# A change to a kernel

A Trainium2 kernel in Tile. Each change is traced through the code before it is run; then its result is given, and at the end why.

## The inputs

From the reference program:

~~~python
D_MODEL = 1024
BATCH = 1
SEQ = 256
DEPTH = 2
GRID_W = 64
CTX_LEN = 256
D_MIX = D_MODEL
MIX_W = D_MIX // 4
EPS = 1e-6
GLA_HEADS = 4
GLA_DK = MIX_W // GLA_HEADS // 2
GLA_DV = MIX_W // GLA_HEADS
GLA_RANK = 16
GLA_GATE_NORM = 16.0
GLA_CHUNK = 16
RET_HEADS = 4
RET_DK = MIX_W // RET_HEADS
RET_DV = MIX_W // RET_HEADS
RET_CHUNK = 64
ROPE_BASE = 10000.0
S5_GROUP_CH = 16
S5_GROUPS = MIX_W // S5_GROUP_CH
S5_STATE = 64
DN_HEADS = 4
DN_DK = MIX_W // DN_HEADS
DN_DV = MIX_W // DN_HEADS
DN_CONV = 5
DN_CHUNK = 64
N_EXPERTS = 16
N_GROUPS = 4
EXPERTS_PER_GROUP = N_EXPERTS // N_GROUPS
TOP_K = 2
D_FF_EXPERT = D_MODEL // 2
N_MOD = 6
D_IN = sum(IN_SIZES)
F32 = jnp.float32
kernel_name = 'hybrid_dit_gla_ret_s5_gdn_moe'
~~~

The reference program's inputs, by name, type and shape:

~~~text
x: float32 [1, 256, 1024]
c: float32 [1, 1024]
ctx: float32 [1, 256, 1024]
c_ctx: float32 [1024]
w_ada: float32 [2, 1024, 6144]
b_ada: float32 [2, 6144]
norm_g: float32 [2, 2, 1024]
w_in: float32 [2, 1024, 3120]
w_out: float32 [2, 1024, 1024]
gla_gk_w: float32 [2, 2, 16, 128]
gla_gk_b: float32 [2, 2, 128]
ret_decay_logit: float32 [2, 2, 4]
s5_lambda_re: float32 [2, 2, 16, 64]
s5_lambda_im: float32 [2, 2, 16, 64]
s5_log_dt: float32 [2, 2, 16]
s5_b_re: float32 [2, 16, 64, 16]
s5_b_im: float32 [2, 16, 64, 16]
s5_c_re: float32 [2, 16, 16, 64]
s5_c_im: float32 [2, 16, 16, 64]
s5_d: float32 [2, 256]
s5_glu_w: float32 [2, 256, 256]
s5_glu_b: float32 [2, 256]
dn_conv_w: float32 [2, 5, 768]
dn_a_log: float32 [2, 2, 4]
dn_dt_bias: float32 [2, 2, 4]
router_w: float32 [1024, 16]
router_b: float32 [16]
moe_w_gate: float32 [2, 16, 1024, 512]
moe_w_up: float32 [2, 16, 1024, 512]
moe_w_down: float32 [2, 16, 512, 1024]
final_norm_g: float32 [1024]
~~~

## The kernel

This version passes the check below. Parts that the changes do not touch are left out, as marked.

~~~python
import numpy as np
import concourse.bass as bass
import concourse.tile as tile
from concourse import mybir
F32 = mybir.dt.float32
F32R = mybir.dt.float32r
BF16 = mybir.dt.bfloat16
I32 = mybir.dt.int32
AF = mybir.ActivationFunctionType
ALU = mybir.AluOpType
AX = mybir.AxisListType
PSUM = bass.MemoryType.PSUM
D = 1024
T = 512
LC = 256
EPS = 1e-6
FLOOR = -43.0
def shape_consts():
    c = {}
    p = np.arange(128)
    u, r = p[:, None], p[None, :]
    c["ident"] = (u == r).astype(np.float32)
# ... lines 23 to 68 left out
EARLY = ("ident", "eps", "ones", "pick")
class Consts:
    def __init__(self, nc, pool, src):
        self.nc, self.src, self.at = nc, src, {}
        blocks = self.blocks()
        widths = [sum(v.shape[1] for n, v in blocks.items() if (n in EARLY) == e) for e in (True, False)]
        self.t = [pool.tile([128, w], F32, name=f"consts{i}") for i, w in enumerate(widths)]
        at = [0, 0]
        for n, v in blocks.items():
            i = int(n not in EARLY)
            self.at[n] = (i, at[i], at[i] + v.shape[1])
            at[i] += v.shape[1]
    @staticmethod
    def blocks():
        b = shape_consts()
        return {n: b[n] for n in sorted(b, key=lambda n: n not in EARLY)}
    def load(self, i):
        a = self.t[0].shape[1]
        self.nc.sync.dma_start(self.t[i], self.src[:, a:] if i else self.src[:, :a])
    def __getitem__(self, k):
        i, a, b = self.at[k]
        return self.t[i][:, a:b]
    @staticmethod
    def array():
        return np.ascontiguousarray(np.concatenate(list(Consts.blocks().values()), axis=1).astype(np.float32))
class K:
    def __init__(self, tc, C, ps, u, sm, ring):
        self.tc, self.nc, self.C, self.ps, self.up, self.sm, self.rp = tc, tc.nc, C, ps, u, sm, ring
        self.eps = C["eps"]
        self.track = "a"
        self.cls, self.at, self.phase = 0, {}, 0
    def bank(self, name, track=None):
        t = track or self.track
        return self.ps.tile([128, 512], F32, name="ps_" + name, tag=t, bufs=BANKS[t])
    def u(self, name, n=1024, track=None):
        t = track or self.track
        return self.up.tile([128, 1024], F32, name=name, tag=t, bufs=TILES[t])[:, :n]
    def order(self, i):
        t = self.tc
        self.at[self.cls] = t.cur_priority
        self.cls = i = i + self.phase
        t.cur_priority = self.at.setdefault(i, 100000 * i)
    def ring(self, name="ring", which=0):
        return self.rp.tile([128, 2048], F32, name=name, tag=f"ring{which}", bufs=RINGS[which])
    def parts(self, src, name, track="w"):
        n = int(np.prod(src.shape[1:]))
        out = []
        for x in ("hi", "lo"):
            t = self.u(f"{name}_{x}", n, track).bitcast(F32R)[:src.shape[0]]
            if len(src.shape) == 3:
                t = t.rearrange("p (a n) -> p a n", a=src.shape[1])
            out.append(t)
        self.nc.scalar.activation(out[0], src, AF.Copy)
        self.nc.vector.tensor_tensor(out[1], src, out[0].bitcast(F32), ALU.subtract)
        return out
    def exp_ln(self):
        self.tc.keep_in_program_order(self.nc.scalar.preload_act_table_set("natural_log_exp_and_others"))
    def s(self, name, shape, bufs=1):
        return self.sm.tile(shape, F32, name=name, tag=name, bufs=bufs)
def sigmoid(nc, t):
    nc.scalar.activation(t, t, AF.Ln, bias=1.0)
    nc.scalar.activation(t, t, AF.Exp, scale=-1.0)
def gla(k, qT, kT, v, zT, gkw, t0):
    nc, C = k.nc, k.C
    nt = 4 - t0
    q0 = t0 * 128
    NQ = nt * 128
    la = k.u("gla_la").rearrange("p (t n) -> p t n", t=4)
    for half in range(2):
        lo = k.bank("gla")
# ... lines 139 to 165 left out
    S = [{}, {}]
# ... lines 167 to 170 left out
            nc.tensor.transpose(p[:, i * 128:(i + 1) * 128], ko[:, d, order[i]], C["ident"])
# ... lines 172 to 183 left out
    A = []
# ... lines 185 to 187 left out
    AD = k.u("gla_AD", 4 * nt * 32).rearrange("p (h t r) -> p h t r", h=4, t=nt)
# ... lines 189 to 220 left out
        xs = [level(lv) if lv > 1 else (qT, kT[:, q0:]) for lv in lvs]
# ... lines 222 to 267 left out
    return oT
def norm_gate(k, oT, gT, center=False):
    nc, C = k.nc, k.C
    n = oT.shape[-1]
# ... lines 272 to 289 left out
def ret(k, qT, kT, v, dlog, t0):
    nc, C = k.nc, k.C
    nt = 4 - t0
    NQ = nt * 128
# ... lines 294 to 319 left out
        pv = p.rearrange("p (a n) -> p a n", a=2)
        xs = x[:, :, o:o + 256]
# ... lines 322 to 327 left out
    for half in range(2):
# ... lines 329 to 333 left out
                nc.tensor.transpose(p[:, o:o + 128], kT[:, hp, tt * 128:(tt + 1) * 128], C["ident"])
        nc.scalar.activation(kr[:, 2 * half:2 * half + 2].rearrange("p t n -> p (t n)"), p, AF.Copy)
    S = [{}, {}]
# ... lines 337 to 357 left out
    A = []
# ... lines 359 to 396 left out
def tri_inverse(nc, N, G, X, P):
    def view(t, row, col, n, nr, ncol, step):
        return bass.AP(tensor=t.tensor, offset=t.offset + col * 32 + row,
                       ap=[list(t.ap[0]), [step, n], [32, ncol], [1, nr]])
    nc.vector.tensor_scalar(view(G, 1, 0, 16, 1, 1, 66), view(N, 1, 0, 16, 1, 1, 66), -1.0, None, op0=ALU.mult)
    for b in (2, 4, 8):
        nb = 16 // b
        step = 2 * b * 33
        C, A = view(N, b, 0, nb, b, b, step), view(G, 0, 0, nb, b, b, step)
        B, O = view(G, b, b, nb, b, b, step), view(G, b, 0, nb, b, b, step)
# ... lines 407 to 416 left out
    def dot(eng, out, left, right, nr, ncol, nk, scratch):
        pv = scratch[:, :ncol * nr * nk].rearrange("p (c r k) -> p c r k", c=ncol, r=nr)
        eng.tensor_tensor(pv, left.rearrange("p k r -> p r k")[:, None].to_broadcast([128, ncol, nr, nk]),
                          right[:, :, None].to_broadcast([128, ncol, nr, nk]), ALU.mult)
        if eng is nc.vector:
            eng.tensor_reduce(out, pv, op=ALU.add, axis=AX.X)
        else:
            while nk > 2:
                nk //= 2
                eng.tensor_tensor(pv[:, :, :, :nk], pv[:, :, :, :nk], pv[:, :, :, nk:2 * nk], ALU.add)
            eng.tensor_tensor(out, pv[:, :, :, 0], pv[:, :, :, 1], ALU.add)
# ... lines 428 to 434 left out
def dn(k, dram, xs, cw, gab, prm, t0):
    nc, C = k.nc, k.C
    nt = 4 - t0
    NQ = nt * 128
# ... lines 439 to 474 left out
    rows = []
    for y in (yk, yv):
        r = k.u("dn_rows")
        for half in range(2):
# ... lines 479 to 483 left out
                    nc.tensor.transpose(p[:, o:o + 128], y[:, hp, tt * 128:(tt + 1) * 128], C["ident"])
# ... lines 485 to 502 left out
    pv = p[:, :64].rearrange("p (a t n) -> p a t n", a=2, t=4)
# ... lines 504 to 511 left out
    be = k.s("dn_be", [128, 4, 8])
# ... lines 513 to 526 left out
        pv = p.rearrange("p (q r) -> p q r", q=16)
        nc.tensor.matmul(pv, C["ident"], C["dn_m" + fb][:, None].to_broadcast([128, 16, 32]), start=True, stop=False)
# ... lines 529 to 562 left out
    k.track = "a"
    N, G = k.u("dn_N"), k.u("dn_G")
# ... lines 565 to 567 left out
    X = k.u("dn_X", 512)
    P = [p[:, i:i + 1024] for p in (k.ring("dn_P", 1), k.ring("dn_P", 1)) for i in (0, 1024)]
# ... lines 570 to 587 left out
    wt, u0, KO = [], [], []
    ke = k.ring("dn_ke", 1)
    KE, KO0 = (ke[:, i:i + 1024].rearrange("p (t h n) -> p t h n", t=4, h=4) for i in (0, 1024))
    for d in range(2):
        f = slice(4 * d, 4 * d + 4)
        VB = vr if d else k.u("dn_VB").rearrange("p (t h n) -> p t h n", t=4, h=4)
        KO.append(kr if d else KO0)
        for out, src, fac, eng in ((KE, kr, eg[:, 0], nc.vector), (VB, vr, be, nc.gpsimd), (KO[d], kr, eg[:, 1], nc.gpsimd)):
# ... lines 596 to 606 left out
        for half in range(2):
# ... lines 608 to 650 left out
    for n in range(16):
        for d in range(2):
# ... lines 653 to 655 left out
            S = sbd[d][n % 2]
# ... lines 657 to 698 left out
    yield oT
def cmul(nc, eng, o, a, b, tmp, neg_im=False):
    eng.tensor_tensor(o[0], a[0], b[0], ALU.mult)
    eng.tensor_tensor(tmp, a[1], b[1], ALU.mult)
    eng.tensor_tensor(o[0], o[0], tmp, ALU.subtract)
    eng.tensor_tensor(o[1], a[0], b[1], ALU.mult)
    eng.tensor_tensor(tmp, a[1], b[0], ALU.mult)
    if neg_im:
        nc.vector.scalar_tensor_tensor(o[1], o[1], -1.0, tmp, op0=ALU.mult, op1=ALU.subtract)
    else:
        eng.tensor_tensor(o[1], o[1], tmp, ALU.add)
def s5_steps(k, lam):
# ... lines 711 to 713 left out
    def w(i):
        return sm[:, i]
    TWO_PI = 6.283185307179586
# ... lines 717 to 754 left out
    for _ in range(3):
# ... lines 756 to 763 left out
def s5(k, dram, dramk, st, get, bc, dskip, gw, gb, t0):
    nc, C = k.nc, k.C
# ... lines 766 to 770 left out
    k.track = "b"
# ... lines 772 to 778 left out
        hi = [pw[:, i, n:n + 1].to_broadcast([128, n, 16]) for i in range(2)]
# ... lines 780 to 783 left out
        pv = pw[:, i].rearrange("p n g -> p g n")
# ... lines 785 to 795 left out
    def spread(eng, name, h, src, a0, pp, neg):
        gs = slice(8 * h, 8 * h + 8)
        o = [k.u(name).rearrange("p (g t c) -> p g t c", g=8, t=8) for _ in range(2)]
        tm = k.u("s5_tm").rearrange("p (g t c) -> p g t c", g=8, t=8)
        cmul(nc, eng, o, [src[:, a0 + i, gs, None].to_broadcast([128, 8, 8, 16]) for i in range(2)],
             [pp[:, i, gs, :, None].to_broadcast([128, 8, 8, 16]) for i in range(2)], tm, neg_im=neg)
        return o
    def matrices(h):
        F = spread(e, "s5_F", h, bbv, 0, pin, False)
        inj = []
        for i in range(2):
            o = k.u("s5_inj")
            for q in range(2):
                p = k.bank("s5_inj")
                for g in range(4):
                    nc.tensor.transpose(p[:, g * 128:(g + 1) * 128], F[i][:, 4 * q + g].rearrange("p t c -> p (t c)"),
                                        C["ident"])
                nc.scalar.activation(o[:, q * 512:(q + 1) * 512], p, AF.Copy)
            inj.append(o.rearrange("p (g n) -> p g n", g=8))
        E = spread(v, "s5_E", h, bcv, 2, pout, True)
        kk = k.u("s5_kk", 480).rearrange("p (s l c) -> p s l c", s=2, l=15)
        pf, pb = ([k.bank("s5_kk")[:, :480].rearrange("p (s l c) -> p s l c", s=2, l=15) for _ in range(2)])
        for s in range(2):
            for q in range(4):
                g = 8 * h + 4 * s + q
                g8 = 4 * s + q
                qs = slice(32 * q, 32 * q + 16)
                for i in range(2):
                    nc.tensor.matmul(pf[qs, s, 8:15], bbv[f, i, g], E[i][f, g8, 0:7], start=i == 0, stop=i == 1)
# ... lines 825 to 828 left out
        for q in range(4):
            qs = slice(32 * q, 32 * q + 16)
            nc.scalar.activation(kk[qs, :, 7:], pf[qs, :, 7:], AF.Copy)
            nc.scalar.activation(kk[qs, :, :7], pb[qs, :, :7], AF.Copy)
            v.tensor_tensor(kk[qs, :, 7], kk[qs, :, 7], dskip[qs, 2 * h:2 * h + 2], ALU.add)
        dv = dramk[h].rearrange("c (s q) n -> q c s n", q=4)
        for q in range(4):
            nc.sync.dma_start(dv[q], kk[32 * q:32 * q + 16].rearrange("p s l c -> p s (l c)"))
        Tm = k.u("s5_T").rearrange("p (g n) -> p g n", g=8)
        for s in range(8):
            nc.sync.dma_start(Tm[16 * s:16 * s + 16], dramk[h][:, :, (7 - s) * 16:(15 - s) * 16])
        return inj, E, Tm
    M0 = matrices(0)
    W = [k.u("s5_W").rearrange("p (g n) -> p g n", g=16) for _ in range(2)]
    R = k.u("s5_R")
# ... lines 844 to 854 left out
    yield
    k.track = "b"
    su = get()
    d0 = dram[0].rearrange("(s c) (h g n) -> h s g c n", s=8, h=2, g=8)
    for h in range(2):
        for s in range(8):
            nc.sync.dma_start(d0[h, s], su[:, h, s])
    u = k.u("s5_u")
    nc.sync.dma_start(u, dram[0])
    u = u.rearrange("p (g n) -> p g n", g=16)
    y = None
    for h in range(2):
        inj, E, Tm = M0 if h == 0 else matrices(1)
        hs = slice(8 * h, 8 * h + 8)
        I = k.u("s5_I").rearrange("p (a g n) -> p a g n", a=2, g=8)
        for i in range(2):
# ... lines 871 to 883 left out
        v.tensor_tensor(I[:, 0], I[:, 0], t[:, 0], ALU.add)
        v.tensor_tensor(I[:, 1], I[:, 1], t[:, 1], ALU.subtract)
        for i in range(2):
            v.tensor_tensor_scan(t[:, i].rearrange("p g n -> p (g n)"), R[:, 512 * h:512 * h + 512],
# ... lines 888 to 891 left out
        e.tensor_tensor(t[:, 1], w[0], t[:, 1], ALU.mult)
        for i, op in ((0, ALU.subtract), (1, ALU.add)):
            v.tensor_tensor(w[i][f, :, 1:], t[f, i, :, :63], I[f, i, :, :63], op)
            x, y1, z1 = (a.rearrange("p g (e n) -> p g e n", e=2) for a in (w[i][b], t[b, i], I[b, i]))
# ... lines 896 to 902 left out
        pv = p[:, :8 * nch].rearrange("p (g n) -> p g n", g=8)
        for g in range(8):
            gg = 8 * h + g
            nc.tensor.matmul(pv[:, g], Tm[:, g], u[:, gg, c0:], start=True, stop=False)
            for i in range(2):
                nc.tensor.matmul(pv[:, g], E[i][:, g].rearrange("p t c -> p (t c)"), W[i][:, gg, c0:], start=False,
                                 stop=i == 1)
        nc.scalar.activation(y[:, hs], pv, AF.Copy)
    z = k.u("s5_z", 16 * nch).rearrange("p (g n) -> p g n", g=16)
    nc.scalar.activation(z, y, AF.Square)
    v.tensor_scalar(z, z, 0.044715, 1.0, op0=ALU.mult, op1=ALU.add)
    v.tensor_tensor(z, z, y, ALU.mult)
    g2 = 2.0 * float(np.sqrt(2.0 / np.pi))
    v.tensor_scalar(z, z, FLOOR / g2, None, op0=ALU.max)
    nc.scalar.activation(z, z, AF.Exp, scale=-g2)
    sigmoid(nc, z)
    e.tensor_tensor(y, y, z, ALU.mult)
    nc.sync.dma_start(dram[1][:, :16 * nch], y)
    yield
    k.track = "b"
    d1 = dram[1][:, :16 * nch].rearrange("(s c) (h g n) -> h s g c n", s=8, h=2, g=8)
    yt = k.u("s5_yt", 16 * nch).rearrange("p (h s n) -> p h s n", h=2, s=8)
    for h in range(2):
        for s in range(8):
            nc.sync.dma_start(yt[:, h, s], d1[h, s])
    gw = gw()
    n = 8 * nch
    out = k.u("s5_out", 2 * n).rearrange("p (a n) -> p a n", a=2)
    for o in range(2):
        p = k.bank("s5_glu")
        for h in range(2):
            nc.tensor.matmul(p[:, :n], gw[:, h, o * 128:(o + 1) * 128], yt[:, h].rearrange("p s n -> p (s n)"),
                             start=h == 0, stop=h == 1)
        x = k.u("s5_e", n)
        v.tensor_scalar(x, p[:, :n], gb[:, o:o + 1], FLOOR, op0=ALU.add, op1=ALU.max)
        nc.scalar.activation(x, x, AF.Exp, scale=-1.0)
        sigmoid(nc, x)
        v.tensor_tensor(out[:, o].rearrange("p (n s) -> p s n", s=8), yt[:, o], x.rearrange("p (s n) -> p s n", s=8),
                        ALU.mult)
    yield out
SECTIONS = dict(gq=(0, 128), gk=(128, 256), gv=(256, 512), gg=(512, 768), gz=(768, 800), rq=(800, 1056), rk=(1056, 1312),
                rv=(1312, 1568), rg=(1568, 1824), su=(1824, 2080), dq=(2080, 2336), dk=(2336, 2592), dv=(2592, 2848),
                dg=(2848, 3104), ab=(3104, 3120))
LOADS = (("dk",), ("dv",), ("dq",), ("gz", "ab"), ("gv",), ("gq", "gk"), ("su",), ("rk",), ("rq",), ("rv",), ("gg",), ("dg",),
         ("rg",))
CAPS = (128, 96)
PARTS = ((6, 6, 0), (6, 2, 0))
VIA = 15
KEPT = ("gz", "gv", "gqk", "rk", "rv", "rq", "gg", "dg", "rg")
def width(load):
    return sum(SECTIONS[n][1] - SECTIONS[n][0] for n in load)
def small_params(a):
    def per_part(x):
        x = np.asarray(x)
        return np.moveaxis(x.reshape(-1, 128), 1, 0)
    def everywhere(x):
        x = np.asarray(x).reshape(1, -1)
        return np.broadcast_to(x, (128, x.size))
    blocks = {}
    if a is None:
        z = np.zeros
        a = dict(b_ada=z((2, 6144)), norm_g=z((2, 2, 1024)), final_norm_g=z(1024), c=z((1, 1024)), c_ctx=z(1024),
                 s5_lambda_re=z((2, 2, 16, 64)), s5_lambda_im=z((2, 2, 16, 64)), s5_log_dt=z((2, 2, 16)),
                 s5_d=z((2, 256)), s5_glu_b=z((2, 256)), ret_decay_logit=z((2, 2, 4)), dn_dt_bias=z((2, 2, 4)),
                 dn_a_log=z((2, 2, 4)), dn_conv_w=z((2, 5, 768)), router_b=z(16), router_w=z((1024, 16)))
    blocks["b_ada"] = per_part(a["b_ada"])
    blocks["norm_g"] = per_part(a["norm_g"])
    blocks["final_g"] = per_part(a["final_norm_g"])
    blocks["c"] = np.concatenate([per_part(a["c"])[:, :, None], per_part(a["c_ctx"])[:, :, None]], 2).reshape(128, 16)
    lam = [np.asarray(a[n]).transpose(1, 3, 0, 2) for n in ("s5_lambda_re", "s5_lambda_im")]
    lam.append(np.repeat(np.asarray(a["s5_log_dt"]).transpose(1, 0, 2)[:, None], 64, 1))
    blocks["lam"] = np.stack(lam, 2).reshape(128, 96)
    for i in range(2):
        d = np.zeros((4, 32, 4, 16), np.float32)
        dd = np.asarray(a["s5_d"])[i].reshape(4, 4, 16)
        for c in range(16):
            d[:, c, :, c] = dd[:, :, c].T
        blocks[f"skip{i}"] = d.reshape(128, 64)
        blocks[f"glu_b{i}"] = per_part(np.asarray(a["s5_glu_b"])[i])
        dl = np.asarray(a["ret_decay_logit"])[i]
        blocks[f"ret{i}"] = np.concatenate(
            [everywhere(dl), np.repeat(dl.reshape(2, 2, 2).transpose(2, 0, 1).reshape(2, 4), 64, 0)], 1)
        blocks[f"dn{i}"] = np.concatenate([everywhere(np.asarray(a["dn_dt_bias"])[i]),
                                           everywhere(np.asarray(a["dn_a_log"])[i])], 1)
        blocks[f"cw{i}"] = np.asarray(a["dn_conv_w"])[i].T.reshape(6, 128, 5).transpose(1, 0, 2).reshape(128, 30)
    blocks["router_b"] = everywhere(a["router_b"])
    w = np.zeros((128, 8, 32), np.float32)
# ... lines 990 to 992 left out
def arrays(a):
# ... lines 994 to 999 left out
    w = a["w_in"].reshape(2, 8, 128, 3120)
    for j, load in enumerate(LOADS):
        cols = np.concatenate([w[..., SECTIONS[n][0]:SECTIONS[n][1]] for n in load], -1)
        out[f"w_in{j}"] = cols.transpose(0, 2, 1, 3).reshape(2, 128, -1)
# ... lines 1004 to 1006 left out
    d = a["moe_w_down"].reshape(32, 4, 128, 2, 512).transpose(0, 3, 2, 1, 4).reshape(32, 2, 128, 2048)
    out["w_moe"] = np.concatenate([g, u, d], 1)
    gk = np.zeros((2, 33, 256), np.float32)
    gk[:, :16, :128] = a["gla_gk_w"][:, 0]
# ... lines 1011 to 1014 left out
    for n in ("s5_b_re", "s5_b_im"):
        bc.append(np.tile(a[n].transpose(0, 2, 1, 3).reshape(2, 64, 256), (1, 2, 1)))
    for n in ("s5_c_re", "s5_c_im"):
        bc.append(np.tile(a[n].transpose(0, 3, 1, 2).reshape(2, 64, 256), (1, 2, 1)))
# ... lines 1019 to 1021 left out
def mods(k, P, sc, w, mod, layer, part):
    nc, C = k.nc, k.C
# ... lines 1024 to 1033 left out
    nc.vector.tensor_tensor(mod[:, 4 * part:4 * part + 4], q[:, :8].rearrange("p (a b) -> p a b", b=2),
                            P["b_ada"][:, o:o + 4][:, :, None].to_broadcast([128, 4, 2]), ALU.add)
def rstd(k, xT, lo, hi):
    nc, C = k.nc, k.C
    n = hi - lo
    p = k.bank("rstd")
    for r in range(4):
        sq = k.u("sq", 2 * n).rearrange("p (a n) -> p a n", a=2)
        nc.scalar.activation(sq, xT.t[r].rearrange("p (a n) -> p a n", a=2)[:, :, lo:hi], AF.Square)
        for e in range(2):
            j = 2 * (r % 2) + e
# ... lines 1045 to 1053 left out
class Rows:
    def __init__(self, k, name, n, track="w", dt=F32):
        self.n, self.per = n, 1024 // n
        self.t = [k.u(name, track=track).bitcast(dt) for _ in range(8 // self.per)]
    def __call__(self, i, a=0, b=None):
        o = (i % self.per) * self.n
        return self.t[i // self.per][:, o + a:o + (self.n if b is None else b)]
def modulate(k, xT, g, mod, shift, lo, parts):
    nc = k.nc
    n = T - lo
    A = k.s("mod_A", [128, 8, 2], bufs=2)
    nc.vector.scalar_tensor_tensor(A, mod[:, 8 * shift + 8:8 * shift + 16], 1.0, g[:, :, None].to_broadcast([128, 8, 2]),
                                   op0=ALU.add, op1=ALU.mult)
    r = rstd(k, xT, lo, T)
    out = [Rows(k, "h_hi", n, dt=F32R), Rows(k, "h_lo", n, dt=F32R)] if parts else Rows(k, "h2", n)
    for i in range(8):
        h = k.u("h", n) if parts else out(i)
        (nc.gpsimd if i % 2 else nc.vector).tensor_tensor(h, xT(i, lo), r, ALU.mult)
        for s in range(2):
            a, b = (0, LC) if s else (LC, T)
            if a >= lo:
                c = slice(a - lo, b - lo)
                if s:
                    nc.vector.tensor_scalar(h[:, c], h[:, c], A[:, i, s:s + 1], mod[:, 8 * shift + i, s:s + 1],
# ... lines 1078 to 1081 left out
        if parts:
            nc.scalar.activation(out[0](i), h, AF.Copy)
            nc.vector.tensor_tensor(out[1](i), h, out[0](i).bitcast(F32), ALU.subtract)
    return out
def product3(nc, p, x, w, i, n, step=512):
    m = p.shape[-1]
    for a, b in ((0, 0), (0, 1), (1, 0)):
        for o in range(0, m, step):
            c = slice(o, min(o + step, m))
            nc.tensor.matmul(p[:, c], x[a], w[b][:, c], start=i + a + b + o == 0, stop=i == n - 1 and a == 1,
                             skip_group_check=True)
def project(k, hT, w, load, t0, take, ready=()):
# ... lines 1094 to 1096 left out
    def parts(src):
        if ready:
            return ready.pop(0)
        k.order(0)
        q = k.parts(src, "wi")
        k.order(2)
        return q
    def done(*a):
        k.order(0)
        take(*a)
        k.order(2)
    if name in ("gv", "rv"):
        ws = []
# ... lines 1110 to 1137 left out
def mixers(k, I, P, S, modulated, load_w, between, layer):
    nc, C = k.nc, k.C
    t0 = 2 * layer
    NQ = T - t0 * 128
# ... lines 1142 to 1153 left out
                nc.tensor.transpose(p[:, t * 16:(t + 1) * 16], z[32:48, t * 128:(t + 1) * 128], C["ident"][32:48, 32:48])
# ... lines 1155 to 1177 left out
    def proj(name, w=None, ready=()):
        j = [name in load for load in LOADS].index(True)
        project(k, hT, load_w(j) if w is None else w, LOADS[j], t0, take, ready)
    def kept(name, n=1024):
        t = k.u("k_" + name, n)
        nc.sync.dma_start(t, keep[name][:, :n])
        return t
    def two(t):
        return t.rearrange("p (a n) -> p a n", a=2)
    def four(t):
        return t.rearrange("p (t n) -> p t n", t=4)
    def s5_in():
        return got["su"].rearrange("p (h s n) -> p h s n", h=2, s=8)
    def glu_w():
        gw = k.u("glu_w", 512)
        nc.sync.dma_start(gw, I["glu_w"][layer])
        return gw.rearrange("p (h n) -> p h n", h=2)
# ... lines 1195 to 1199 left out
    k.track = "b"
# ... lines 1201 to 1221 left out
    k.track = "a"
# ... lines 1223 to 1230 left out
    k.track = "b"
# ... lines 1232 to 1239 left out
    k.order(4)
    k.track = "a"
    o = ret(k, two(kept("rq", 2 * NQ)), two(kept("rk")), four(kept("rv")), P[f"ret{layer}"], t0)
    o_ret = norm_gate(k, o, two(kept("rg", 2 * NQ)), center=True)
    k.order(6)
    return [o_gla, o_ret, o_s5, o_dn]
def out_project(k, ws, mix, xT, mod, t0):
    nc = k.nc
    q0 = t0 * 128
    for m in range(8):
        o = (m % 2) * 128
        q = k.parts(ws[m // 2][:, :, o:o + 128], "wo", "a")
        p = k.bank("out_project", "ap"[m % 2])[:, :T - q0]
        for i in range(8):
# ... lines 1254 to 1259 left out
def route(k, h2, P, nt, cap):
    nc, C = k.nc, k.C
    v = nc.vector
    buf = k.u("rt")
    x, sel, ms, oh1, oh2, rank, t = (buf[:, i * 64:i * 64 + nt * 16].rearrange("p (t e) -> p t e", t=nt)
                                     for i in range(7))
    rsel, cwo, cw = (k.s(n, [128, 4, 16])[:, :nt] for n in ("rt_rsel", "rt_cwo", "rt_cw"))
    nc.gpsimd.memset(ms, -1e30)
    p = k.bank("route")
    pv = p[:, :nt * 16].rearrange("p (t e) -> p t e", t=nt)
    rw = P["router_w"].rearrange("p (i e) -> p i e", i=8)
    q = k.bank("route")[:, :nt * 128]
    for i in range(8):
        j = i % 4
        nc.tensor.matmul(q[32 * j:32 * j + 32], rw[:, i], h2(i), start=i < 4, stop=i >= 4)
    s = k.u("rt_q", nt * 128)
    nc.scalar.activation(s, q, AF.Copy)
    for tt in range(nt):
        nc.tensor.matmul(pv[:, tt], s[:, tt * 128:(tt + 1) * 128], C["pick16"], start=True, stop=True)
    v.tensor_scalar(x, pv, FLOOR, None, op0=ALU.max)
    nc.scalar.activation(x, x, AF.Exp, scale=-1.0)
    v.tensor_scalar(x, x, 1.0, None, op0=ALU.add)
    v.reciprocal(x, x)
    v.tensor_tensor(sel, x, P["router_b"][:, None].to_broadcast([128, nt, 16]), ALU.add)
    pr = buf[:, 512:512 + nt * 24].rearrange("p (t g e) -> p t g e", t=nt, g=4)
    sv = sel.rearrange("p t (g e) -> p t g e", g=4)
    for i, (l, r) in enumerate(((sv[..., 0:2], sv[..., 2:4]), (sv[..., 0::2], sv[..., 1::2]),
                                (sv[..., 0:2], sv[..., 3:1:-1]))):
        v.tensor_tensor(pr[..., 2 * i:2 * i + 2], l, r, ALU.add)
# ... lines 1289 to 1291 left out
    def first_max(o, src, w):
        n = src.shape[-1]
        mb = m[:, :, None].to_broadcast([128, nt, n])
        v.tensor_reduce(m, src, op=ALU.max, axis=AX.X)
        v.tensor_tensor(o, src, mb, ALU.is_equal)
        v.tensor_tensor(o, o, w[:, None].to_broadcast([128, nt, n]), ALU.mult)
        v.tensor_reduce(m, o, op=ALU.max, axis=AX.X)
        v.tensor_tensor(o, o, mb, ALU.is_equal)
    g1 = k.s("rt_g1", [128, 4, 4])[:, :nt]
    first_max(g1, g, C["desc16"][:, 12:])
# ... lines 1302 to 1307 left out
    pv = k.bank("route")[:, :(nt + 1) * 16].rearrange("p (t e) -> p t e", e=16)
    nc.tensor.matmul(pv[:, :nt], C["before"], t, start=True, stop=False, skip_group_check=True)
    for tt in range(1, nt + 1):
        nc.tensor.matmul(pv[:, tt:], C["ones"], t[:, :nt + 1 - tt], start=False, stop=tt == nt, skip_group_check=True)
    v.scalar_tensor_tensor(rsel, t, -1e4, pv[:, :nt], op0=ALU.mult, op1=ALU.add)
    mx = k.s("rt_mx", [128, 1])
    mxi = k.sm.tile([128, 1], I32, name="rt_mxi", tag="rt_mxi", bufs=2)
# ... lines 1315 to 1319 left out
    e = k.s("rt_e", [128, 2, 4])[:, :, :nt]
    for i, oh in enumerate((oh1, oh2)):
        for o, src in ((r, rank), (s, x), (e, C["asc16"][:, None].to_broadcast([128, nt, 16]))):
            v.tensor_tensor(t, oh, src, ALU.mult)
# ... lines 1324 to 1328 left out
    wm = k.s("rt_wm", [128, 2, 4], bufs=2)[:, :, :nt]
    v.tensor_tensor(cw, oh1, s[:, 0, :, None].to_broadcast([128, nt, 16]), ALU.mult)
    v.tensor_tensor(t, oh2, s[:, 1, :, None].to_broadcast([128, nt, 16]), ALU.mult)
    v.tensor_tensor(cw, cw, t, ALU.add)
    v.scalar_tensor_tensor(cwo, rank, float(cap), cw, op0=ALU.is_ge, op1=ALU.mult)
    v.tensor_scalar(ok, r, float(cap), None, op0=ALU.is_lt)
    v.tensor_tensor(wm, s, ok, ALU.mult)
    v.tensor_scalar(r, r, float(cap - 1), None, op0=ALU.min)
    v.scalar_tensor_tensor(r, e, float(cap), r, op0=ALU.mult, op1=ALU.add)
    v.tensor_scalar(r, r, float(VIA * cap - 1), None, op0=ALU.min)
    v.scalar_tensor_tensor(wm, e, float(VIA), wm, op0=ALU.is_lt, op1=ALU.mult)
    slot = k.sm.tile([128, 2, 4], I32, name="rt_slot", tag="rt_slot", bufs=2)
    v.tensor_copy(slot[:, :, :nt], r)
    return rsel, slot, wm, cwo, mxi, cw
def moe(k, I, P, S, h2, xT, mod, load_e, between, layer):
    nc, C = k.nc, k.C
    cap = CAPS[layer]
    nt = 4 - 2 * layer
    q0 = T - nt * 128
    k.track = "b"
    rsel, slot, wm, cwo, mxi, cw = route(k, h2, P, nt, cap)
    hi, lo = [], []
    for t in range(nt):
        a, b = k.u("h2_hi", track="a"), k.u("h2_lo", track="a")
        hi.append(a.bitcast(F32R))
        lo.append(b.bitcast(F32R))
        for half in range(2):
            p = k.bank("moe", "a")
            for i in range(4):
                nc.tensor.transpose(p[:, i * 128:(i + 1) * 128], h2(4 * half + i, t * 128, (t + 1) * 128), C["ident"])
            c = slice(512 * half, 512 * half + 512)
            nc.scalar.activation(hi[t][:, c], p, AF.Copy)
            nc.vector.tensor_tensor(lo[t][:, c], p, a[:, c], ALU.subtract)
    def add(acc, t):
        c = q0 + t * 128
        s = 1 if c < LC else 0
        for half in range(2):
            p = k.bank("moe")
            for i in range(4):
                o = 512 * half + 128 * i
                nc.tensor.transpose(p[:, i * 128:(i + 1) * 128], acc[:, o:o + 128], C["ident"])
            for i in range(4):
                m = 4 * half + i
                x = xT(m, c, c + 128)
                nc.vector.scalar_tensor_tensor(x, p[:, i * 128:(i + 1) * 128], mod[:, 40 + m, s:s + 1], x, op0=ALU.mult,
                                               op1=ALU.add)
    def split_into(hi, lo, src):
        nc.scalar.activation(hi, src, AF.Copy)
        nc.vector.tensor_tensor(lo, src, hi.bitcast(F32), ALU.subtract)
    def split(w):
        qs = [k.parts(w[:, 1024 * i:1024 * i + 1024], "w") for i in range(2)]
        return [[x[:, 512 * i:512 * i + 512] for x in q] for q in qs for i in range(2)]
    def product(p, xs, ws, first, last):
        n = len(ws)
        for i, ((xh, xl), (wh, wl)) in enumerate(zip(xs, ws)):
            nc.tensor.matmul(p, xh, wh, start=first and i == 0, stop=False)
            nc.tensor.matmul(p, xh, wl, start=False, stop=False)
            nc.tensor.matmul(p, xl, wh, start=False, stop=last and i == n - 1)
    def gather(e):
        sel = k.u("sel", nt * 128).bitcast(F32R).rearrange("p (t s) -> p t s", t=nt)[:, :, :cap]
        nc.vector.tensor_tensor(sel, C["iota"][:, None, :cap].to_broadcast([128, nt, cap]),
                                rsel[:, :, e:e + 1].to_broadcast([128, nt, cap]), ALU.is_equal)
        xr = k.u("xr")
        for half in range(2):
            d = slice(512 * half, 512 * half + 512)
            p = k.bank("gather", "a")
            for t in range(nt):
                nc.tensor.matmul(p[:cap], sel[:, t], hi[t][:, d], start=t == 0, stop=False)
                nc.tensor.matmul(p[:cap], sel[:, t], lo[t][:, d], start=False, stop=t == nt - 1)
            if half:
                nc.vector.tensor_copy(xr[:cap, d], p[:cap])
            else:
                nc.scalar.activation(xr[:cap, d], p[:cap], AF.Copy)
        x = [k.u("xe").rearrange("p (i s) -> p i s", i=8)[:, :, :cap] for _ in range(2)]
        for half in range(2):
            p = k.bank("gather", "a")
            pv = p[:, :4 * cap].rearrange("p (i s) -> p i s", i=4)
            for i in range(4):
                o = 512 * half + 128 * i
                nc.tensor.transpose(pv[:, i], xr[:cap, o:o + 128], C["ident"][:cap, :cap])
            i = slice(4 * half, 4 * half + 4)
            nc.scalar.activation(x[0][:, i].bitcast(F32R), pv, AF.Copy)
            nc.vector.tensor_tensor(x[1][:, i].bitcast(F32R), pv, x[0][:, i], ALU.subtract)
        if e >= VIA:
            s = k.u("back", nt * 128).rearrange("p (t s) -> p t s", t=nt)[:, :, :cap]
            nc.vector.tensor_tensor(s, sel, cw[:, :, e:e + 1].to_broadcast([128, nt, cap]), ALU.mult)
            p = k.bank("back", "a")
            for t in range(nt):
                nc.tensor.transpose(p[:cap, t * 128:(t + 1) * 128], s[:, t], C["ident"])
            b = k.u("backT", nt * 256).bitcast(F32R).rearrange("p (a n) -> p a n", a=2)[:cap]
            split_into(b[:, 0], b[:, 1], p[:cap, :nt * 128])
            back.append(b)
        return [(x[0][:, i].bitcast(F32R), x[1][:, i].bitcast(F32R)) for i in range(8)]
    def into(xs, e, j):
        p = k.bank("up", "p")[:cap]
        for half in range(2):
            product(p, xs[4 * half:4 * half + 4], split(weight(e, j + half)), half == 0, half == 1)
        return p
    def weight(e, i):
        return load_e(e, i) if e else first[i]
    first = [load_e(0, i) for i in range(6)]
    Y = S["Y"][layer]
    back, before, ys = [], [], []
    xs = gather(0)
    pg, pu = into(xs, 0, 0), into(xs, 0, 2)
    n = nc.values_load(mxi[:1], min_val=0, max_val=T)
    with k.tc.If(n > cap):
        NT = nt * 128
        acc = [k.u("ov_acc") for _ in range(nt)]
        for a in acc:
            nc.gpsimd.memset(a, 0.0)
        with k.tc.For_i(0, 16, 1) as e:
            def weights(i):
                src = I["w_moe"][bass.ds(e + 16 * layer, 1), i].rearrange("a p n -> p (a n)")
                ws = [k.u("ov_w", track="w") for _ in range(2)]
                for h in range(2):
                    nc.sync.dma_start(ws[h], src[:, 1024 * h:1024 * h + 1024])
                return [w[:, o:o + 512] for w in ws for o in (0, 512)]
            ws = [weights(0) + weights(1), weights(2) + weights(3)]
            act = []
            for f in range(4):
                og, ou = k.bank("moe"), k.bank("moe")
                for w, p in zip(ws, (og, ou)):
                    for i in range(8):
                        nc.tensor.matmul(p[:, :NT], w[i][:, f * 128:f * 128 + 128], h2(i), start=i == 0, stop=i == 7)
                if f % 2 == 0:
                    act.append(k.u("ov_act"))
                a = act[-1][:, (f % 2) * NT:(f % 2 + 1) * NT]
                nc.scalar.activation(a, og[:, :NT], AF.Silu)
                nc.vector.tensor_tensor(a, a, ou[:, :NT], ALU.mult)
            for half in range(2):
                ws = weights(4 + half)
                for t in range(nt):
                    p = k.bank("moe")
                    for f in range(4):
                        o = (f % 2) * NT + t * 128
                        nc.tensor.matmul(p, act[f // 2][:, o:o + 128], ws[f], start=f == 0, stop=f == 3)
                    c = slice(512 * half, 512 * half + 512)
                    nc.vector.scalar_tensor_tensor(acc[t][:, c], p, cwo[:, t, 0:1], acc[t][:, c], op0=ALU.mult,
                                                   op1=ALU.add)
            tmp = k.s("ov_tmp", [128, 4, 16])[:, :nt]
            nc.vector.tensor_copy(tmp[:, :, :15], cwo[:, :, 1:])
            nc.vector.tensor_copy(cwo[:, :, :15], tmp[:, :, :15])
        for t in range(nt):
            add(acc[t], t)
    for e in range(16):
        if e:
            pu = into(xs, e, 2)
        act = k.u("act", 512)
        nc.scalar.activation(act[:cap], pg, AF.Silu)
        if e == 15:
            k.exp_ln()
        nc.vector.tensor_tensor(act[:cap], act[:cap], pu, ALU.mult)
        if e < 15:
            xs = gather(e + 1)
        p = k.bank("actT", "b")
        for f in range(4):
            nc.tensor.transpose(p[:, f * cap:(f + 1) * cap], act[:cap, f * 128:(f + 1) * 128], C["ident"][:cap, :cap])
        aT = k.u("actT").rearrange("p (a n) -> p a n", a=2)[:, :, :4 * cap]
        nc.scalar.activation(aT[:, 0].bitcast(F32R), p[:, :4 * cap], AF.Copy)
        nc.vector.tensor_tensor(aT[:, 1].bitcast(F32R), p[:, :4 * cap], aT[:, 0], ALU.subtract)
        ar = aT.bitcast(F32R)
        acts = [(ar[:, 0, f * cap:(f + 1) * cap], ar[:, 1, f * cap:(f + 1) * cap]) for f in range(4)]
        if e < 15:
            pg = into(xs, e + 1, 0)
        y = k.u("y")
        if e >= VIA:
            ys.append([x.bitcast(F32R)[:cap] for x in (y, k.u("y"))])
        for half in range(2):
            p = k.bank("down", "a")
            product(p[:cap], acts, split(weight(e, 4 + half)), True, True)
            c = slice(512 * half, 512 * half + 512)
            o = y[:cap, c]
            if e >= VIA:
                split_into(ys[-1][0][:, c], ys[-1][1][:, c], p[:cap])
            elif half:
                nc.vector.tensor_copy(o, p[:cap])
            else:
                nc.scalar.activation(o, p[:cap], AF.Copy)
        if e < VIA:
            nc.scalar.dma_start(Y[e * cap:(e + 1) * cap], y[:cap])
        if e == 15:
            k.order(7)
            between(PARTS[layer][2], True)
            k.order(6)
        if e == VIA - 1:
            for t in range(nt):
                ya, yb = k.u("ya", track="a"), k.u("yb", track="a")
                for i, o in ((0, ya), (1, yb)):
                    nc.gpsimd.indirect_dma_start(out=o, out_offset=None, in_=Y[:VIA * cap],
                                                 in_offset=bass.IndirectOffsetOnAxis(ap=slot[:, i, t:t + 1], axis=0))
                nc.scalar.activation(ya, ya, AF.Copy, scale=wm[:, 0, t:t + 1])
                nc.vector.scalar_tensor_tensor(ya, yb, wm[:, 1, t:t + 1], ya, op0=ALU.mult, op1=ALU.add)
                before.append(ya)
    ps = [k.bank("last", "aaaabbpp"[m])[:, :nt * 128] for m in range(8)]
    for m, p in enumerate(ps):
        for i in range(16 - VIA):
            for n, (u, w) in enumerate(((0, 0), (0, 1), (1, 0))):
                nc.tensor.matmul(p, ys[i][u][:, m * 128:(m + 1) * 128], back[i][:, w], start=i == 0 and n == 0, stop=False,
                                 skip_group_check=True)
    for t in range(nt):
        for m, p in enumerate(ps):
            nc.tensor.matmul(p[:, t * 128:(t + 1) * 128], before[t][:, m * 128:(m + 1) * 128], C["ident"], start=False,
                             stop=True, skip_group_check=True)
    for s in (1, 0):
        a, b = (0, LC) if s else (LC, T)
        if a >= q0:
            for m, p in enumerate(ps):
                x = xT(m, a, b)
                nc.vector.scalar_tensor_tensor(x, p[:, a - q0:b - q0], mod[:, 40 + m, s:s + 1], x, op0=ALU.mult,
                                               op1=ALU.add)
def trunk(tc, I, out):
    nc = tc.nc
    from contextlib import ExitStack
    with ExitStack() as st:
        pool = lambda n, b, **kw: st.enter_context(tc.tile_pool(name=n, bufs=b, **kw))
        pp, ring, u, sm = pool("pp", 1), pool("ring", 1), pool("u", 1), pool("sm", 1)
        ps, dr = pool("ps", 1, space=PSUM), pool("dr", 1, space=bass.MemoryType.DRAM)
        nc.scalar.preload_act_table_set("natural_log_exp_and_others")
        shapes = {n: x.shape[1] for n, x in small_params(None).items()}
        P, o = {}, 0
        pt = pp.tile([128, sum(shapes.values())], F32, name="params")
        nc.sync.dma_start(pt, I["params"])
        for n, w in shapes.items():
            P[n] = pt[:, o:o + w]
            o += w
        C = Consts(nc, pp, I["consts"])
        C.load(0)
        k = K(tc, C, ps, u, sm, ring)
        def load(src, n=2048, which=0):
            w = k.ring(which=which)
            nc.sync.dma_start(w[:, :n], src)
            return w
        def rows(src):
            x = Rows(k, "xT", T, "b")
            for i, t in enumerate(x.t):
                nc.sync.dma_start(t, src[:, 1024 * i:1024 * i + 1024])
            return x
        xT = rows(I["xT"])
        mod = [pp.tile([128, 48, 2], F32, name=f"mod{i}") for i in range(2)]
        S = dict(dram=[dr.tile([128, 1024], F32, name=f"scratch{i}") for i in range(4)],
                 dram5=[dr.tile([16, 8, 240], F32, name=f"scratch5{i}") for i in range(2)],
                 xT=dr.tile([128, 4096], F32, name="xT_kept"),
                 keep=[{n: dr.tile([128, 1024], F32, name=f"keep_{n}{i}") for n in KEPT} for i in range(2)],
                 Y=[dr.tile([VIA * CAPS[i], 1024], F32, name=f"Y{i}") for i in range(2)])
        S["s5"] = s5_steps(k, P["lam"].rearrange("p (a g) -> p a g", a=3))
        sc = pp.tile([128, 8, 32], F32, name="sc")
# ... lines 1576 to 1581 left out
        nc.vector.tensor_tensor(sc[:, :, :2], cv.rearrange("p (i s) -> p i s", s=2), cs.rearrange("p (i s) -> p i s", s=2),
                                ALU.mult)
        assert 4 + sum(map(sum, PARTS)) == 24
        todo = [(i, j) for i in range(2) for j in range(12)]
        def condition(first=False, both=False):
            i, j = todo.pop(0)
            src = [I["w_ada"][12 * i + j, h] for h in range(2)]
            if first and j == 3:
                w = [[k.u("w_ada", track="w") for _ in range(2)] for _ in src]
                for ts, x in zip(w, src):
                    for a, t in enumerate(ts):
                        nc.sync.dma_start(t, x[:, 1024 * a:1024 * a + 1024])
                w = [[t[:, o:o + 512] for t in ts for o in (0, 512)] for ts in w]
            else:
                w = [load(x, which=h * (first or both)) for h, x in enumerate(src)]
                w = [[t[:, 512 * i:512 * i + 512] for i in range(4)] for t in w]
            mods(k, P, sc, w, mod[i], i, j)
        for _ in range(4):
            condition(True)
        for layer in range(2):
# ... lines 1602 to 1604 left out
            def load_w(j):
                n = 8 * width(LOADS[j])
                return load(I[f"w_in{j}"][layer], n)[:, :n].rearrange("p (i n) -> p i n", i=8)
            def between(n, both=False):
                for _ in range(n):
                    condition(both=both)
            def modulated():
                k.track = "a"
                return modulate(k, xT, g[:, layer, 0], mod[layer], 0, 0, True)
            if layer:
                for i, t in enumerate(xT.t):
                    nc.sync.dma_start(S["xT"][:, 1024 * i:1024 * i + 1024], t)
            mix = mixers(k, I, P, S, modulated, load_w, between, layer)
            ws = [load(I["w_out"][4 * layer + i], which=i % 2).rearrange("p (i n) -> p i n", i=8) for i in range(4)]
            xT = rows(S["xT"] if layer else I["xT"])
            out_project(k, ws, mix, xT, mod[layer], t0)
            k.order(7)
            between(PARTS[layer][1], True)
            k.order(6)
            k.track = "a"
            h2 = modulate(k, xT, g[:, layer, 1], mod[layer], 3, t0 * 128, False)
            moe(k, I, P, S, h2, xT, mod[layer], lambda e, i: load(I["w_moe"][16 * layer + e, i], which=i % 2),
                between, layer)
        k.track = "b"
        r = rstd(k, xT, LC, T)
        for h in range(2):
# ... lines 1631 to 1635 left out
TILES = dict(a=8, b=12, w=12)
BANKS = dict(a=4, b=2, p=2)
RINGS = (3, 3)
def build(nc, shapes):
    I = {n: nc.dram_tensor("in_" + n, list(s), F32, kind="ExternalInput").ap() for n, s in shapes.items()}
    out = nc.dram_tensor("out", [128, 2048], F32, kind="ExternalOutput").ap()
    with tile.TileContext(nc, schedule_with_timeline_sim=True) as tc:
        trunk(tc, I, out)
def kernel(**inputs):
    import concourse.bacc as bacc
    from concourse.bass_utils import run_bass_kernel_spmd
    arr = arrays(inputs)
    nc = bacc.Bacc("TRN2", target_bir_lowering=False, num_devices=1)
    build(nc, {n: x.shape for n, x in arr.items()})
    r = run_bass_kernel_spmd(nc, [{"in_" + n: x for n, x in arr.items()}], core_ids=[0])
    o = r.results[0]["out"]
    return np.ascontiguousarray(o.reshape(128, 8, 256).transpose(2, 1, 0).reshape(1, 256, 1024))
~~~

## The check

Each version is built for the chip and then run in the instruction-level simulator with its race detector on. The run must end, and the outputs must be finite and agree with the reference within bounds. A version can fail by a data race, a semaphore race, a deadlock, NaN or inf, wrong values, a read of memory that it has not written, or a refusal by the build. The simulator fills memory that was never written with NaN and refuses most reads of bytes that still belong to an earlier tile. Tile gives a tile its slot at its first write; tiles of one tag take their slots in the order in which the code first writes them, while other ready work may be reordered; a deadlock over slots is found when the kernel is built.

## Change 1, to the kernel above

~~~diff
--- before.py
+++ after.py
@@ -948,6 +948,7 @@
 CAPS = (128, 96)
 PARTS = ((6, 6, 0), (6, 2, 0))
 VIA = 15
+XTAGS = (("w", "b"), ("a", "b"))
 KEPT = ("gz", "gv", "gqk", "rk", "rv", "rq", "gg", "dg", "rg")
 def width(load):
     return sum(SECTIONS[n][1] - SECTIONS[n][0] for n in load)
@@ -1385,40 +1386,37 @@
             nc.tensor.matmul(p, xh, wl, start=False, stop=False)
             nc.tensor.matmul(p, xl, wh, start=False, stop=last and i == n - 1)
     def gather(e):
-        sel = k.u("sel", nt * 128).bitcast(F32R).rearrange("p (t s) -> p t s", t=nt)[:, :, :cap]
-        nc.vector.tensor_tensor(sel, C["iota"][:, None, :cap].to_broadcast([128, nt, cap]),
-                                rsel[:, :, e:e + 1].to_broadcast([128, nt, cap]), ALU.is_equal)
-        xr = k.u("xr")
-        for half in range(2):
-            d = slice(512 * half, 512 * half + 512)
-            p = k.bank("gather", "a")
-            for t in range(nt):
-                nc.tensor.matmul(p[:cap], sel[:, t], hi[t][:, d], start=t == 0, stop=False)
-                nc.tensor.matmul(p[:cap], sel[:, t], lo[t][:, d], start=False, stop=t == nt - 1)
-            if half:
-                nc.vector.tensor_copy(xr[:cap, d], p[:cap])
+        sel = k.u("sel", 2 * nt * cap).bitcast(F32R).rearrange("p (t g s) -> p t g s", t=nt, g=2)
+        nc.vector.tensor_tensor(sel, C["iota"][:, None, None, :cap].to_broadcast([128, nt, 2, cap]),
+                                rsel[:, :, e:e + 2, None].to_broadcast([128, nt, 2, cap]), ALU.is_equal)
+        n = 2 * cap
+        xs = [k.u("xe", 4 * n, track=XTAGS[layer][e // 2 % 2]).bitcast(F32R) for _ in range(4)]
+        out = [[], []]
+        for m in range(8):
+            p = k.bank("gather", "a")[:, :2 * n]
+            for i, rows in enumerate((hi, lo)):
+                for t in range(nt):
+                    nc.tensor.matmul(p[:, i * n:(i + 1) * n], rows[t][:, m * 128:(m + 1) * 128],
+                                     sel[:, t].rearrange("p g s -> p (g s)"), start=t == 0, stop=t == nt - 1)
+            x = xs[m // 2][:, m % 2 * 2 * n:(m % 2 + 1) * 2 * n]
+            if m % 2:
+                nc.scalar.activation(x, p, AF.Copy)
             else:
-                nc.scalar.activation(xr[:cap, d], p[:cap], AF.Copy)
-        x = [k.u("xe").rearrange("p (i s) -> p i s", i=8)[:, :, :cap] for _ in range(2)]
-        for half in range(2):
-            p = k.bank("gather", "a")
-            pv = p[:, :4 * cap].rearrange("p (i s) -> p i s", i=4)
-            for i in range(4):
-                o = 512 * half + 128 * i
-                nc.tensor.transpose(pv[:, i], xr[:cap, o:o + 128], C["ident"][:cap, :cap])
-            i = slice(4 * half, 4 * half + 4)
-            nc.scalar.activation(x[0][:, i].bitcast(F32R), pv, AF.Copy)
-            nc.vector.tensor_tensor(x[1][:, i].bitcast(F32R), pv, x[0][:, i], ALU.subtract)
-        if e >= VIA:
+                nc.vector.tensor_copy(x, p)
+            for g in range(2):
+                out[g].append((x[:, g * cap:(g + 1) * cap], x[:, n + g * cap:n + (g + 1) * cap]))
+        for g in range(2):
+            if e + g < VIA:
+                continue
             s = k.u("back", nt * 128).rearrange("p (t s) -> p t s", t=nt)[:, :, :cap]
-            nc.vector.tensor_tensor(s, sel, cw[:, :, e:e + 1].to_broadcast([128, nt, cap]), ALU.mult)
+            nc.vector.tensor_tensor(s, sel[:, :, g], cw[:, :, e + g:e + g + 1].to_broadcast([128, nt, cap]), ALU.mult)
             p = k.bank("back", "a")
             for t in range(nt):
                 nc.tensor.transpose(p[:cap, t * 128:(t + 1) * 128], s[:, t], C["ident"])
             b = k.u("backT", nt * 256).bitcast(F32R).rearrange("p (a n) -> p a n", a=2)[:cap]
             split_into(b[:, 0], b[:, 1], p[:cap, :nt * 128])
             back.append(b)
-        return [(x[0][:, i].bitcast(F32R), x[1][:, i].bitcast(F32R)) for i in range(8)]
+        return out
     def into(xs, e, j):
         p = k.bank("up", "p")[:cap]
         for half in range(2):
@@ -1426,11 +1424,10 @@
         return p
     def weight(e, i):
         return load_e(e, i) if e else first[i]
-    first = [load_e(0, i) for i in range(6)]
     Y = S["Y"][layer]
     back, before, ys = [], [], []
-    xs = gather(0)
-    pg, pu = into(xs, 0, 0), into(xs, 0, 2)
+    xs, after = gather(0)
+    first = [load_e(0, i) for i in range(6)]
     n = nc.values_load(mxi[:1], min_val=0, max_val=T)
     with k.tc.If(n > cap):
         NT = nt * 128
@@ -1471,16 +1468,17 @@
             nc.vector.tensor_copy(cwo[:, :, :15], tmp[:, :, :15])
         for t in range(nt):
             add(acc[t], t)
+    pg = into(xs, 0, 0)
     for e in range(16):
-        if e:
-            pu = into(xs, e, 2)
+        pu = into(xs, e, 2)
         act = k.u("act", 512)
         nc.scalar.activation(act[:cap], pg, AF.Silu)
         if e == 15:
             k.exp_ln()
         nc.vector.tensor_tensor(act[:cap], act[:cap], pu, ALU.mult)
-        if e < 15:
-            xs = gather(e + 1)
+        xs = after
+        if e % 2 and e < 15:
+            xs, after = gather(e + 1)
         p = k.bank("actT", "b")
         for f in range(4):
             nc.tensor.transpose(p[:, f * cap:(f + 1) * cap], act[:cap, f * 128:(f + 1) * 128], C["ident"][:cap, :cap])
~~~

### Trace

1. The hunks, in diff order.
- `XTAGS = (("w", "b"), ("a", "b"))` is new: a tag per layer and pair parity.
- `gather` now serves two experts. `sel` holds `2 * nt * cap` columns in tag b. Four `xe` tiles take the tag from `XTAGS`, and `xr` and its transposes are gone. `hi`/`lo` become the stationary operand, PSUM comes from bank tag a, and two lists are returned.
- The `back` block loops over g with index `e + g`.
- `first = [load_e(0, i) ...]` moves behind `gather(0)`.
- `pg, pu = into(xs, 0, 0), into(xs, 0, 2)` leaves its place before `If`. `pg = into(xs, 0, 0)` now stands after it, and `pu` is formed in every trip.
- In the expert loop, `xs = after` runs each trip, and `gather(e + 1)` runs only for odd e below 15.

2. Shapes of `sel`. Layer 0 has nt=4, cap=128, so 2·4·128 = 1024 columns, exactly one tile. Layer 1 has nt=2, cap=96, so 384. The slice `rsel[:, :, e:e + 2, None]` has e = 0, 2, ..., 14, and its last end is 16 of 16. The inputs and output have three free dimensions, as `dot` also uses. The indices close.

3. Shapes of `xe` and of the bank. n is 256 or 192. `k.u("xe", 4 * n)` is 1024 or 768 columns, and `p` is 512 or 384 fp32, within a 2 KiB bank. For m=0, x covers 0:512 of xs[0]; for m=1, 512:1024; for m=7, the upper half of xs[3]. Each block holds hi g0, hi g1, lo g0, lo g1. `x[:, g * cap:...]` and `x[:, n + g * cap:...]` pick those out, so the pair (xh, xl) is right.

4. Are two groups in one bank a fault? For i=0 the group runs t=0..3 over columns 0:n with start at t=0 and stop at t=3, and ends before i=1 starts. The second start clears the bank's written-bits, not its data (the Trainium skill, PSUM page), and nothing accumulates into columns 0:n afterwards. The groups are sequential, not interleaved, so the sums stand.

5. Values. `out[d, slot] = sum over tokens of hi[token, d] * sel[token, slot]` is the transposed gather. A one-hot column picks one already split F32R value, so hi and lo arrive without another split. `product` takes xh as [128, cap] stationary, as before. Values close.

6. The expert rotation. Before the loop, xs = expert 0 and after = expert 1. At e=0, `xs = after` gives expert 1, and `pg = into(xs, 1, 0)` uses it; at e=1 `pu = into(xs, 1, 2)` matches. At e=1, gather(2) gives experts 2 and 3, and pg for expert 2 uses the first. At e=13, gather(14) gives 14 and 15; at e=14 xs = 15. At e=15 xs is set but not used. `pu` for e=0 reads xs of expert 0 before the reassignment. Correct.

7. `back`. Only gather(14) with g=1 reaches 15, so one entry is appended, and cw is indexed at 15. The final loop over `16 - VIA` = 1 reads `back[0]`. This closes.

8. Slots of tag a in layer 0. hi and lo take 2·4 = 8 of 8, so `xe` cannot go there; the tags are w and b. In layer 1, hi and lo take 4 and `xe` 4, giving 8 of 8. `ya`/`yb` come at e=14, after gather(14), the last reader of hi and lo. No lack appears there.

9. Slots of tag b at the overflow block, layer 0. xT is `Rows(k, "xT", T, "b")`: n=512, per=2, 4 tiles, which `add` updates. `ov_acc` takes 4 and `ov_act` 2, so 10 of 12. `sel` and `rt` have their last readers before this block. Tag b fits.

10. Slots of tag w at the same block. `modulate(..., False)` ends in `Rows(k, "h2", n)`, and `Rows.__init__` has `track="w"`. With n=512 it makes 8 // 2 = 4 tiles in w. The overflow matmuls read `h2(i)` inside `For_i`, so these 4 stay live through it. `ws = [weights(0) + weights(1), weights(2) + weights(3)]` makes two tiles `ov_w` per call, 8 in w. In the old code that is 4 + 8 = 12, equal to `TILES["w"]`, because splits made before the `If` had been read out and `xe` lay in b.

11. Are the 8 `ov_w` tiles really live together? f=0 reads all of ws[0] for `og` and all of ws[1] for `ou`. Each of the 4 trips over f reads all 8 again, through f=3. `og`, `ou` use bank tag b with 2 banks, first written in code order og0, ou0, og1, so og1 cannot pass ou0, which needs ws[1]. Thus no `ov_w` tile of ws[0] can be finished before ws[1] is loaded. All 8 are needed at once.

12. What does the new `xe` add? For layer 0, e=0 the tag is `XTAGS[0][0]` = "w", so four `xe` tiles are written by gather(0) before the `If`. Their readers are `into(xs, 0, ...)`, now after the `If`, and, for expert 1's halves of the same tiles, `into(xs, 1, ...)` later still. Demand in w is 4 h2 + 4 xe + 8 ov_w = 16 against 12.

13. Can reordering rescue it? The `xe` tiles come before `ov_w` in tag w and so get slots first. Their readers need `split` parts, which `k.parts(..., "w")` also takes from w and which are first written after the `ov_w` tiles in code order. So `xe` cannot be released before `ov_w` is served, and h2 is held by the loop itself. After h2 and `xe`, 4 slots are left: `weights(0)` and `weights(1)` fit, and the first tile of `weights(2)` waits for ever. The branch is built whatever the runtime value of n, so the data does not matter.

14. Layer 1, for completeness: h2 has n=256, 2 tiles in w, plus 8 `ov_w`, 10 of 12; `xe` of pair 0 is in a. The fault is layer 0 only. The left-out lines of `modulate` lie in its per-tile arithmetic and do not change where `h2` is allocated.

15. Weighing: arithmetic, pairing, PSUM groups and indices close. The w tag in layer 0 is short by four slots on every schedule, and the scheduler meets this while building, before any simulation. The forecast is a slot deadlock at the build.

Verdict before the run: it deadlocks (chance of passing: 5 in 100).

### Result

The version deadlocked.

~~~text
DeadlockException: Deadlock detected!
Tile ring_5487 (needed by I-5488, InstDMACopy from kernel.py::1558) is waiting for a slot of tag 'ring0' of pool 'ring' (bufs=3); all of that tag's slots are held by ring_5117, ring_5121, ring_5125.
Tile ring_5509 (needed by I-5510, InstDMACopy from kernel.py::1558) is waiting for a slot of tag 'ring1' of pool 'ring' (bufs=3); all of that tag's slots are held by ring_5119, ring_5123, ring_5127.
Tile ov_w_5164 (needed by I-5143, BassTileConditionalBlock from kernel.py::1432) is waiting for a slot of tag 'w' of pool 'u' (bufs=12); only 8 of that tag's slots are held (by h2_4844, h2_4845, h2_4846, h2_4847, xe_5033, xe_5034, xe_5035, xe_5036), but this control-flow block can't start until as many are free as its body uses.
If the tiles on a line above must be live at the same time, raise bufs= for their tag or give some of them another tag.
  line 1647, in kernel: build(nc, {n: x.shape for n, x in arr.items()})
  line 1640, in build: with tile.TileContext(nc, schedule_with_timeline_sim=True) as tc:
~~~

## Trying a fix

Steps 12 and 13 found this: `ov_w_5164` waits in tag w, where four `h2` and four `xe` hold 8 of 12 and the block needs 8. The held rings follow from it. Swapping layer 0's tags would need 14 of 12 in b, so `gather(0)` must follow the block.

~~~diff
--- before.py
+++ after.py
@@ -1427,5 +1427,4 @@
     Y = S["Y"][layer]
     back, before, ys = [], [], []
-    xs, after = gather(0)
     first = [load_e(0, i) for i in range(6)]
     n = nc.values_load(mxi[:1], min_val=0, max_val=T)
@@ -1469,4 +1468,5 @@
         for t in range(nt):
             add(acc[t], t)
+    xs, after = gather(0)
     pg = into(xs, 0, 0)
     for e in range(16):
~~~

At the `If`, layer 0 holds only four `h2` in w, so the eight `ov_w` fit exactly; b needs 10 of 12. The six `first` tiles fill both rings, but the block uses neither. `rsel`, `hi` and `lo` survive the block unchanged. Afterwards `h2` is free and `xe` fits in w. The tightest later place is b around `gather(14)`, about 12 of 12 with `backT`. A hidden fault in the paired gather, never simulated so far, is the remaining risk. Chance of passing: 84 in 100.

The patched version passed the check.

The run confirms that the slot shortage is gone and that the paired gather passes; the patched version was not run on a chip. The patch cures the fault for the check. It gives up placing the first gather ahead of the `If`, and keeps the paired gather otherwise. "so `gather(0)` must follow the block" is too strong: the eight `ov_w` tiles that the body needs at once could also be cut by loading weights in smaller pieces.

## Why change 1 failed

By the message, this `If` block can't start until as many of tag w's slots are free as its body uses, so here the tiles held across the block add to the body's demand. The rule comes from the message, which prints no body size; the count comes from the code.

Before the change `xe` lay in tag b and its readers stood ahead of the `If`, so tag w needed 4 + 8 = 12 slots, its exact size.

On a chip. The build stops while the instructions are being ordered, so no program exists and nothing reaches a chip.

The trace in hindsight. The forecast was right, and by the true cause: step 12 decides it, after steps 10 and 11 establish the live tiles.

One step is false. Step 13 says "`weights(0)` and `weights(1)` fit, and the first tile of `weights(2)` waits for ever". By the message the whole block waits until its body's slots are free, so no `ov_w` tile gets one.

Step 14 sums layer 1 to 10 of 12; no line of the message names a tile of layer 1, and the patched version, which leaves that sum as it was, built there too. The failing run did not test the value and indexing steps. The patched version passed with the same gather, pairing and PSUM groups, which bears out steps 2 to 7. The ring waits were not foreseen; they were gone once the block could start.

To carry over. When a change moves a tile's readers behind an `If`, or gives the tile a new tag, add the tiles held across the block to the slots its whole body uses, for each tag, because this message shows that the block cannot start on a partial supply.
